# A change to a kernel

A Trainium2 kernel in Tile. Each change is traced through the code before it is run; then its result is given, and at the end why.

## The reference

~~~python
import jax, jax.numpy as jnp
from jax import lax
import numpy as np
D_MODEL = 1024
BATCH = 1
SEQ = 1024
DEPTH = 1
DEC_BATCH = 8
DEC_SEQ = 8
PAST_LEN = 8192
PAGE_SIZE = 128
N_META = 16
D_CONV = D_MODEL
D_POOL = D_MODEL
CONV_WIDTH = 31
POOL_WINDOWS = (2, 4, 8, 16)
N_POOL_GROUPS = len(POOL_WINDOWS)
POOL_GROUP = D_POOL // N_POOL_GROUPS
POOL_MAX = max(POOL_WINDOWS)
CONV_BUF = CONV_WIDTH - 1
POOL_BUF = POOL_MAX - 1
RMS_EPS = 1e-6
LN_EPS = 1e-5
SPLITS = (D_CONV, D_CONV, D_CONV, D_POOL, D_POOL, D_MODEL, D_MODEL)
D_IN = sum(SPLITS)
kernel_name = "gated_conformer_conv_multiscale_pool_decoder_step"
def rmsnorm(x, g):
    xf = x.astype(jnp.float32)
    y = xf * lax.rsqrt(jnp.mean(xf * xf, axis=-1, keepdims=True) + RMS_EPS)
    return (y * g.astype(jnp.float32)).astype(x.dtype)
def layernorm(x, g, b):
    xf = x.astype(jnp.float32)
    mu = jnp.mean(xf, axis=-1, keepdims=True)
    var = jnp.mean(jnp.square(xf - mu), axis=-1, keepdims=True)
    y = (xf - mu) * lax.rsqrt(var + LN_EPS)
    return (y * g.astype(jnp.float32) + b.astype(jnp.float32)).astype(x.dtype)
def causal_depthwise_conv(u, buf, w, b):
    ext = jnp.concatenate([buf.astype(u.dtype), u], axis=1)
    y = lax.conv_general_dilated(ext, w[:, None, :].astype(u.dtype), window_strides=(1,), padding='VALID',
                                 dimension_numbers=('NWC', 'WIO', 'NWC'), feature_group_count=u.shape[-1])
    return y + b.astype(u.dtype), ext[:, -CONV_BUF:]
def multiscale_pool(u, buf, start_pos):
    T = u.shape[1]
    ext = jnp.concatenate([buf.astype(u.dtype), u], axis=1)
    cs = jnp.cumsum(ext.astype(jnp.float32), axis=1)
    cs = jnp.pad(cs, ((0, 0), (1, 0), (0, 0)))
    hi = cs[:, POOL_BUF + 1:POOL_BUF + 1 + T]
    pos = start_pos + jnp.arange(T)
    outs = []
    for g, w in enumerate(POOL_WINDOWS):
        sl = slice(g * POOL_GROUP, (g + 1) * POOL_GROUP)
        lo = cs[:, POOL_BUF + 1 - w:POOL_BUF + 1 - w + T, sl]
        cnt = jnp.minimum(w, pos + 1).astype(jnp.float32)[None, :, None]
        outs.append((hi[..., sl] - lo) / cnt)
    mean = jnp.concatenate(outs, axis=-1)
    return (mean - u.astype(jnp.float32)).astype(u.dtype), ext[:, -POOL_BUF:]
def mixer_layer(x, buf_conv, buf_pool, start_pos, norm_g, w_in, conv_w, conv_b, ln_g, ln_b,
                w_conv_out, w_pool_mix, pool_scale, w_pool_out, w_out):
    h = rmsnorm(x, norm_g)
    z = jnp.einsum('btd,de->bte', h, w_in)
    idx = np.cumsum(SPLITS)[:-1].tolist()
    a_val, a_gate, a_silu, p_in, p_silu, g_a, g_b = jnp.split(z, idx, axis=-1)
    u = a_val * jax.nn.sigmoid(a_gate)
    c, new_conv = causal_depthwise_conv(u, buf_conv, conv_w, conv_b)
    c = jax.nn.silu(layernorm(c, ln_g, ln_b)) * jax.nn.silu(a_silu)
    br_a = jnp.einsum('btc,cd->btd', c, w_conv_out)
    pooled, new_pool = multiscale_pool(p_in, buf_pool, start_pos)
    B_, T_ = pooled.shape[:2]
    pg = pooled.reshape(B_, T_, N_POOL_GROUPS, POOL_GROUP)
    q = jnp.einsum('btgc,gce->btge', pg, w_pool_mix).reshape(B_, T_, D_POOL)
    q = q * pool_scale * jax.nn.silu(p_silu)
    br_b = jnp.einsum('btc,cd->btd', q, w_pool_out)
    merged = jax.nn.sigmoid(g_a) * br_a + jax.nn.sigmoid(g_b) * br_b
    return x + jnp.einsum('btd,de->bte', merged, w_out), new_conv, new_pool
def run_trunk(x, bufs_conv, bufs_pool, start_pos, norm_g, w_in, conv_w, conv_b, ln_g, ln_b,
              w_conv_out, w_pool_mix, pool_scale, w_pool_out, w_out, final_g):
    new_c, new_p = [], []
    for l in range(DEPTH):
        x, nc, npool = mixer_layer(x, bufs_conv[l], bufs_pool[l], start_pos, norm_g[l], w_in[l], conv_w[l],
                                   conv_b[l], ln_g[l], ln_b[l], w_conv_out[l], w_pool_mix[l], pool_scale[l],
                                   w_pool_out[l], w_out[l])
        new_c.append(nc)
        new_p.append(npool)
    return rmsnorm(x, final_g), jnp.stack(new_c), jnp.stack(new_p)
def setup_inputs(seed: int = 0) -> dict:
    key = jax.random.key(seed)
    ks = jax.random.split(key, 20)
    f32 = jnp.float32
    nrm = lambda k, s, sc: jax.random.normal(k, s, f32) * sc
    return {
        'x_prompt': nrm(ks[0], (BATCH, SEQ, D_MODEL), 1.0),
        'x_sample': nrm(ks[1], (DEC_BATCH, DEC_SEQ, D_MODEL), 1.0),
        'state_conv': nrm(ks[2], (DEPTH, DEC_BATCH, CONV_BUF, D_CONV), 0.5),
        'state_pool': nrm(ks[3], (DEPTH, DEC_BATCH, POOL_BUF, D_POOL), 1.0),
        'meta_tokens': nrm(ks[4], (N_META, D_MODEL), 1.0),
        'norm_g': 1.0 + nrm(ks[5], (DEPTH, D_MODEL), 0.1),
        'w_in': nrm(ks[6], (DEPTH, D_MODEL, D_IN), D_MODEL ** -0.5),
        'conv_w': nrm(ks[7], (DEPTH, CONV_WIDTH, D_CONV), CONV_WIDTH ** -0.5),
        'conv_b': nrm(ks[8], (DEPTH, D_CONV), 0.01),
        'ln_g': 1.0 + nrm(ks[9], (DEPTH, D_CONV), 0.1),
        'ln_b': nrm(ks[10], (DEPTH, D_CONV), 0.01),
        'w_conv_out': nrm(ks[11], (DEPTH, D_CONV, D_MODEL), D_CONV ** -0.5),
        'w_pool_mix': nrm(ks[12], (DEPTH, N_POOL_GROUPS, POOL_GROUP, POOL_GROUP), POOL_GROUP ** -0.5),
        'pool_scale': 1.0 + nrm(ks[13], (DEPTH, D_POOL), 0.1),
        'w_pool_out': nrm(ks[14], (DEPTH, D_POOL, D_MODEL), D_POOL ** -0.5),
        'w_out': nrm(ks[15], (DEPTH, D_MODEL, D_MODEL), D_MODEL ** -0.5),
        'final_g': 1.0 + nrm(ks[16], (D_MODEL,), 0.1),
    }
def reference(x_prompt, x_sample, state_conv, state_pool, meta_tokens, norm_g, w_in, conv_w, conv_b,
              ln_g, ln_b, w_conv_out, w_pool_mix, pool_scale, w_pool_out, w_out, final_g):
    B = x_prompt.shape[0]
    meta = jnp.broadcast_to(meta_tokens.astype(x_prompt.dtype)[None], (B, N_META, D_MODEL))
    xp = jnp.concatenate([meta, x_prompt], axis=1)
    zc = jnp.zeros((DEPTH, B, CONV_BUF, D_CONV), x_prompt.dtype)
    zp = jnp.zeros((DEPTH, B, POOL_BUF, D_POOL), x_prompt.dtype)
    yp, new_state_conv_prompt, new_state_pool_prompt = run_trunk(
        xp, zc, zp, 0, norm_g, w_in, conv_w, conv_b, ln_g, ln_b, w_conv_out, w_pool_mix,
        pool_scale, w_pool_out, w_out, final_g)
    y_prompt = yp[:, N_META:]
    y_sample, new_state_conv_sample, new_state_pool_sample = run_trunk(
        x_sample, state_conv, state_pool, PAST_LEN, norm_g, w_in, conv_w, conv_b, ln_g, ln_b,
        w_conv_out, w_pool_mix, pool_scale, w_pool_out, w_out, final_g)
    return (y_prompt, y_sample, new_state_conv_prompt, new_state_pool_prompt,
            new_state_conv_sample, new_state_pool_sample)
_drawn_inputs = setup_inputs
def setup_inputs(seed=0):
    import zlib
    import numpy as np
    out = dict(_drawn_inputs(seed))
    spreads = {}
    factors = {'conv_b': 8.0, 'ln_b': 30.904}
    for name, (base, spread) in spreads.items():
        noise = np.random.default_rng([zlib.crc32(name.encode()), seed]).standard_normal(out[name].shape)
        drawn = base * np.exp(spread * noise) if base else spread * noise
        out[name] = __import__('jax').numpy.asarray(drawn.astype(out[name].dtype))
    for name, factor in factors.items():
        out[name] = (out[name] * factor).astype(out[name].dtype)
    return out
~~~

## The kernel

This version passes the check below. Parts that the changes do not touch are left out, as marked.

~~~python
from collections import deque
from contextlib import ExitStack
import concourse.bass as bass
import concourse.tile as tile
from concourse import mybir
from concourse._compat import with_exitstack
F32 = mybir.dt.float32
F32R = mybir.dt.float32r
AF = mybir.ActivationFunctionType
ALU = mybir.AluOpType
AX = mybir.AxisListType
P = 128
D = 1024
NK = D // P
NQ = NK // 2
META = 16
SEQ = 1024
TP = META + SEQ
DB, DS = 8, 8
TS = DB * DS
TALL = TP + TS
N1 = TALL // 3
T2 = TALL - META
CW = 31
CB = CW - 1
PB = 15
HM, HP, HS = META // 2, SEQ // 2, TS // 2
HT = HM + HP + HS
H2 = HP + HS
UNITS1 = ((0, HT // 2), (HT // 2, HT))
UNITS2 = ((HM, HM + H2 // 2), (HM + H2 // 2, HT))
UNITS3 = ((0, H2 // 2), (H2 // 2, H2))
ES = CB + DS
PS = PB + DS
WINDOWS = (2, 4, 8, 16)
RMS_EPS = 1e-6
LN_EPS = 1e-5
NSLOT, NWS, NOP, NZ = 34, 10, 6, 11
WARM = 8
NX = 6
BLOCKS = "g0 v0 p6 p7 g1 v1"
ORDER = "g1 v1 g2 v2 g3 v3 q0 q1 q2 q3 b0 b1 b2 b3 a0 a1 a2 a3 s0 s1 s2 s3"
LEAD_LOAD, LEAD_SUM, LEAD_SPLIT = 8, 5, 4
T_PRODUCT = 3.0
ON_DVE = ("q4",)
def t_op(n):
    return 0.22 + n / 960
VG, GG, SG, PG, PSG, GAG, GBG = (8 * i for i in range(7))
OFF_NG, OFF_CB, OFF_LG, OFF_LB, OFF_PS, OFF_CW = 0, 8, 16, 24, 32, 40
NPAR = 40 + NK * CW
# ... lines 51 to 72 left out
):
    nc = tc.nc
    act, dve, pe, pool, sp = nc.scalar, nc.vector, nc.tensor, nc.gpsimd, nc.sync
    const = ctx.enter_context(tc.tile_pool(name="const", bufs=1))
    wp = ctx.enter_context(tc.tile_pool(name="wp", bufs=1))
    sl = ctx.enter_context(tc.tile_pool(name="sl", bufs=NSLOT))
    sm = ctx.enter_context(tc.tile_pool(name="sm", bufs=2))
    dram = ctx.enter_context(tc.tile_pool(name="dram", bufs=1, space=bass.MemoryType.DRAM))
    ps2 = ctx.enter_context(tc.tile_pool(name="ps2", bufs=4, space=bass.MemoryType.PSUM))
    def slot(name, shape=(T2,), dt=F32):
        return sl.tile([P, *shape], dt, tag="slot", name=name, bufs=NSLOT)
    def bank2(name):
        return ps2.tile([P, 2, 512], F32, tag="bank2", name=name, bufs=4)
    ctx.enter_context(tc.manual_schedule(engines={e.engine for e in (act, dve, pe, pool, sp)}))
    pv = const.tile([P, NPAR], F32, name="pv")
    ones32 = slot("ones32", (P,))
    ones = const.tile([P, P], F32R, name="ones")
    pool.memset(ones32, 1.0 / D)
    pool.tensor_copy(ones, ones32)
    def col(off, i):
        return pv[:, off + i : off + i + 1]
    def split(dst_h, dst_l, src):
        act.copy(dst_h, src)
        dve.tensor_tensor(dst_l, src, dst_h.bitcast(F32), ALU.subtract)
    def split_dma(dst_h, dst_l, src):
        act.copy(dst_h, src)
        act.mul(dst_l, dst_h.bitcast(F32), -1.0)
        pool.dma_start(out=dst_l, in_=src, accum_op=ALU.add)
    def half_raw(name):
        return wp.tile([P, NQ, P], F32, tag="ws", name=name, bufs=NWS)
    def op_tile(name, shape):
        return wp.tile([P, *shape], F32R, tag="wop", name=name, bufs=NOP)
    def half(name, n=HT, dt=F32):
        return wp.tile([P, n], dt, tag="z", name=name, bufs=NZ, padded_shape=[P, HT])
    def half2(name, n):
        return half(name, n).rearrange("p (a b) -> p a b", a=2)
    def v3(ap, n):
        return ap.rearrange("p (a b) -> p a b", b=n)
    def gemm(out, w, xs, units, ks, first, last):
        for k in ks:
            for i, (a, b) in enumerate(((0, 0), (0, 1), (1, 0))):
                for u, (lo, hi) in enumerate(units):
                    pe.matmul(
                        out[:, u, : hi - lo],
                        w(k, a),
                        xs(k, b)[:, lo:hi],
                        start=first and k == ks[0] and i == 0,
                        stop=last and k == ks[-1] and i == 2,
                        skip_group_check=True,
                    )
    due = []
    clock = {"pe": 0.0, "dve": 0.0, "step": 0}
    def defer(steps, run):
        due.append((clock["step"] + steps, run))
    def step(us):
        clock["step"] += 1
        clock["pe"] += us
        for x in [x for x in due if x[0] <= clock["step"]]:
            due.remove(x)
            x[1]()
    def refine(r, a, t):
        dve.tensor_tensor(t, r, r, ALU.mult)
        dve.scalar_tensor_tensor(t, t, -0.5, a, ALU.mult, ALU.mult)
        dve.scalar_tensor_tensor(r, t, 1.5, r, ALU.add, ALU.mult)
    def totals(s, n, name):
        return total_products(total_parts(s, n, name), n, name)
    def total_parts(s, n, name):
        hl = [slot(f"sum{x}_{name}", (2, n), F32R) for x in "hl"]
        split(hl[0], hl[1], s)
        return hl
# ... lines 143 to 156 left out
        act.activation(r, r, AF.Exp, scale=-0.5)
# ... lines 158 to 164 left out
    def scale_x(k, h, c):
        src = xs[k][:, h, c]
        hi, lo = xg[h][k][:, 0, c], xg[h][k][:, 1, c]
        act.mul(hi, src, col(OFF_NG, k))
        dve.scalar_tensor_tensor(lo, src, col(OFF_NG, k), hi.bitcast(F32), ALU.mult, ALU.subtract)
    warm = bank2("warm")
    for _ in range(WARM):
        pe.matmul(warm[:, 0, :P], ones32, ones32, start=True, stop=True)
    NF = 4
    d_raw = dram.tile([NK, P, 2, HT], F32, name="d_raw")
# ... lines 175 to 181 left out
    def raw_part(i, lo, hi):
        return w_raw[i][lo // NQ][:, lo % NQ : (hi - 1) % NQ + 1]
    def load_first(i, lo, hi):
        sp.dma_start(out=raw_part(i, lo, hi), in_=w_in[PG + i][:, lo:hi])
    def split_first(i, lo, hi):
        split(ws[i][0][:, lo:hi], ws[i][1][:, lo:hi], raw_part(i, lo, hi))
    def load_x(k, h, c):
        sp.dma_start(out=xs[k][:, h, c], in_=xT[k, :, h * HT + c.start : h * HT + c.stop])
# ... lines 190 to 204 left out
    def keep_raw(j, h, ps):
        z = half(f"rawp{j}{h}")
        act.copy(v3(z, HT // 2), ps[:, :, : HT // 2])
        act.dma_start(out=d_raw[j][:, h], in_=z)
    def plain(out, w, h, ks):
        gemm(
            out,
            lambda k, s: w[s][:, k],
            lambda k, s: xg[h][k][:, s],
            UNITS1,
            ks,
            ks[0] == 0,
            ks[-1] == NK - 1,
        )
# ... lines 219 to 237 left out
    def squares(ks):
        for k in ks:
            if k == 0:
                act.activation(xsum, xs[0], AF.Square)
            else:
                sq = slot(f"xsq{k}", (2, HT))
                act.activation(sq, xs[k], AF.Square)
                dve.tensor_tensor(xsum, xsum, sq, ALU.add)
# ... lines 246 to 249 left out
        ps = bank2(f"pp{i}0")
# ... lines 251 to 255 left out
    def plain1(i):
        outs[i] = bank2(f"pp{i}1")
        plain(outs[i], ws[i], 1, every)
    plain1(0)
# ... lines 260 to 262 left out
    hx = [[], []]
    def split_x(h, ks, how):
        for k in ks:
            t = slot(f"hx{h}{k}", (2, HT), F32R)
            how(t[:, 0], t[:, 1], xs[k][:, h])
            hx[h].append(t)
    def norm_x(ks):
        for k in ks:
            dve.scalar_tensor_tensor(xs[k], xs[k], col(OFF_NG, k), rms, ALU.mult, ALU.mult)
            split_x(0, (k,), split)
    plain1(1)
    keep_raw(1, 1, outs[1])
    plain1(2)
    norm_x((0,))
    keep_raw(2, 1, outs[2])
    norm_x((1, 2, 3))
    plain1(3)
    keep_raw(3, 1, outs[3])
# ... lines 281 to 283 left out
    norm_x((7,))
    split_x(1, (0, 1), split)
    plain1(5)
    keep_raw(5, 1, outs[5])
    split_x(1, (2, 3, 4, 5, 6, 7), split)
    todo = deque()
    def spend(n, count=1):
        clock["dve"] += count * t_op(n)
    def push(group, soon=False):
        todo.insert(1 if soon and todo else len(todo), deque(group))
    def fill(until=None):
        while todo and (until is None or clock["dve"] < until):
            if not todo[0]:
                todo.popleft()
                continue
            cost, run = todo[0].popleft()
            clock["dve"] += cost
            run()
    class Block:
        def __init__(self, src, name):
            self.name, self.src = name, src
        def load(self):
            self.raw = [half_raw(f"raw{b}_{self.name}") for b in range(2)]
            for b in range(2):
                sp.dma_start(out=self.raw[b], in_=self.src[:, b * NQ : (b + 1) * NQ])
        def split(self, how=split_dma):
            self.op = []
            for b in range(2):
                o = op_tile(f"w{b}_{self.name}", (2, NQ, P))
                how(o[:, 0], o[:, 1], self.raw[b])
                self.op.append(o)
        def __call__(self, k, s):
            return self.op[k // NQ][:, s, k % NQ]
    class Weights:
        def __init__(self, src, name):
            self.name = name
            a, b, c, d = (x[:, i * NQ : (i + 1) * NQ] for x in src for i in range(2))
            self.src = {"a": ("a", a), "q3": ("c", c), "q2": ("d", d), "b": ("b", b)}
            self.raw, self.op = {}, {}
        def load(self, what):
            if what in self.src:
                key, src = self.src[what]
                self.raw[key] = half_raw(f"{key}_{self.name}")
                sp.dma_start(out=self.raw[key], in_=src)
        def sum(self, what):
            sums = {"q3": (("q3", "a", "c"),), "q2": (("q1", "c", "d"), ("q2", "q1", "a")), "q4": (("q4", "q2", "b"),)}
            for key, x, y in sums.get(what, ()):
                self.raw[key] = half_raw(f"{key}_{self.name}")
                dve.tensor_tensor(self.raw[key], self.raw[x], self.raw[y], ALU.add)
                spend(512)
        def split(self, what):
            o = op_tile(f"wo{what}_{self.name}", (2, NQ, P))
            if what in ON_DVE:
                split(o[:, 0], o[:, 1], self.raw[what])
                spend(512)
            else:
                split_dma(o[:, 0], o[:, 1], self.raw[what])
            self.op[what] = o
    queue = []
    def prepare(t):
        for lead, f in (
            (LEAD_LOAD, Weights.load),
            (LEAD_SUM, Weights.sum),
            (LEAD_SPLIT, Weights.split),
        ):
            if 0 <= t + lead < len(queue):
                w, what = queue[t + lead]
                f(w, what)
    def product(out, w, t, units, first, last):
        prepare(clock["t"])
        gemm(out, lambda k, s: w[:, s, k], lambda k, s: t[k][:, s], units, tuple(range(NQ)), first, last)
        clock["t"] += 1
        step(T_PRODUCT)
    def seven(w, units, put):
        n = units[0][1] - units[0][0]
        name = w.name
        def product_of(out, what, t, first, last):
            product(out, w.op.pop(what), t_ops[t], units, first, last)
        def keep(what):
            z = half2(f"{what}_{name}", 2 * n)
            act.copy(z, x[:, :, :n])
            return z
        x = bank2(f"px_{name}")
        product_of(x, "a", "11", True, False)
        yield
        v = bank2(f"pv_{name}")
        product_of(v, "q3", "T3", True, False)
        yield
        y = bank2(f"py_{name}")
        act.copy(y[:, :, :n], x[:, :, :n])
        fill(clock["pe"])
        product_of(x, "q2", "T2", False, False)
        c2 = keep("c2")
        fill(clock["pe"])
        product_of(y, "b", "21", False, True)
        put(0, 0, y[:, :, :n])
        fill(clock["pe"])
        product_of(x, "q1", "T1", False, False)
        c4 = keep("c4")
        fill(clock["pe"])
        yield
        fill(clock["pe"] - t_op(2 * n))
        dve.scalar_tensor_tensor(c4, v[:, :, :n], -1.0, c4, ALU.mult, ALU.subtract)
        spend(2 * n)
        product_of(x, "q4", "22", False, True)
        put(0, 1, x[:, :, :n])
        yield
        fill(clock["pe"])
        product_of(v, "d", "T4", False, True)
        put(1, 1, c4)
        yield
        dve.scalar_tensor_tensor(c2, v[:, :, :n], -1.0, c2, ALU.mult, ALU.subtract)
        spend(2 * n)
        put(1, 0, c2)
        fill(clock["pe"])
    d_pool, d_q, d_sga, d_sgb, d_sa, d_c, d_tb = (
        dram.tile([NK, P, 2, H2], F32, name=f"d_{x}") for x in ("pool", "q", "sga", "sgb", "sa", "c", "tb")
    )
    st = ctx.enter_context(tc.tile_pool(name="st", bufs=2))
    def parts(z):
        return z[:, :HM], z[:, HM : HM + HP], z[:, HM + HP :]
    def parts4(z):
        return z[:, :HM], z[:, HM : HM + HP], v3(z[:, HM + HP :], DS)
    lraw = {}
    def pool_load(j):
        if j < NK:
            lraw[j] = [half(f"lraw{j}{h}") for h in range(2)]
            for h in range(2):
                sp.dma_start(out=lraw[j][h], in_=d_raw[j][:, h])
            lraw[j].append(st.tile([P, DB, PB], F32, tag="pst", name=f"pst{j}", bufs=3))
            sp.dma_start(out=lraw[j][2], in_=spool[j])
    def pool_work(j):
        w = WINDOWS[j // 2]
        cur = []
        def start():
            e = slot(f"pe{j}", (TP,))
            es = st.tile([P, DB, PS], F32, tag="pes", name=f"pes{j}", bufs=2)
            cur.extend((e, es, e, es))
            stage = lraw[j][2]
            for h in range(2):
                dst = (
                    e[:, h * HM : (h + 1) * HM],
                    e[:, META + h * HP : META + (h + 1) * HP],
                    es[:, h * DB // 2 : (h + 1) * DB // 2, PB:],
                )
                for o, r, f in zip(dst, parts4(lraw[j][h]), parts4(rms[:, h])):
                    if j < NX:
                        dve.tensor_tensor(o, r, f, ALU.mult)
                    else:
                        dve.tensor_copy(o, r)
            pool.tensor_copy(es[:, :, :PB], stage)
            pool.tensor_copy(stage, es[:, :, DS:])
            defer(2, lambda: sp.dma_start(out=o_pp[j], in_=e[:, TP - PB : TP]))
            defer(1, lambda: sp.dma_start(out=o_ps[j], in_=stage))
        def window(d):
            lo = 2 * d - 1
            s, ss = cur[2:]
            cur[2] = slot(f"pw{j}_{d}", (TP,))
            cur[3] = st.tile([P, DB, PS], F32, tag="pws", name=f"pws{j}_{d}")
            dve.tensor_tensor(cur[2][:, lo:], s[:, lo:], s[:, lo - d : TP - d], ALU.add)
            dve.tensor_tensor(cur[3][:, :, lo:], ss[:, :, lo:], ss[:, :, lo - d : PS - d], ALU.add)
        def last():
            e, es, s, ss = cur
            o = slot(f"pool{j}", (2, H2))
            dve.scalar_tensor_tensor(
                o[:, :, :HP], v3(s[:, META:], HP), 1.0 / w, v3(e[:, META:], HP), ALU.mult, ALU.subtract
            )
            for h in range(2):
                c = slice(h * DB // 2, (h + 1) * DB // 2)
                dve.scalar_tensor_tensor(
                    v3(o[:, h, HP:], DS), ss[:, c, PB:], 1.0 / w, es[:, c, PB:], ALU.mult, ALU.subtract
                )
            defer(1, lambda: sp.dma_start(out=d_pool[j], in_=o))
        work = [(0.0, lambda: pool_load(j + 1)), (2 * (t_op(HP) + 0.5), start)]
        d = 1
        while d < w:
            work.append((t_op(TP) + t_op(DB * PS), lambda d=d: window(d)))
            d *= 2
        work.append((t_op(SEQ) + t_op(TS), last))
        return work
    def flat(z):
        return z.rearrange("p a b -> p (a b)")
    def gate_pair(i, base, name, func, dst, keep=None, n=H2):
        def put(b, h, z):
            o = z
            if not b:
                o = half2(f"z{name}{i}{b}{h}", n)
            act.activation(o, z, func)
            if keep is None:
                act.dma_start(out=dst[2 * i + b][:, h], in_=flat(o))
            else:
                keep[2 * i + b, h] = flat(o)
        return [(w_in[base + 2 * i], w_in[base + 2 * i + 1], f"{name}{i}", UNITS2 if n == H2 else UNITS1, put)]
    glu_gate, pool_gate = {}, {}
    def value_pair(i):
        def put(b, h, z):
            glu(2 * i + b, h, glu_gate.pop((2 * i + b, h)), z)
            if (b, h) in ((0, 1), (1, 0)):
                Conv(2 * i + b)
        return [(w_in[VG + 2 * i], w_in[VG + 2 * i + 1], f"v{i}", UNITS1, put)]
    csum = []
    d_e = dram.tile([NK, P, CB + TP], F32, name="d_e")
    d_es = dram.tile([NK, P, DB, DS], F32, name="d_es")
    zeros = const.tile([P, CB], F32, name="zeros")
    pool.memset(zeros, 0.0)
    for i in range(NK):
        sp.dma_start(out=d_e[i][:, :CB], in_=zeros)
    class Conv:
        fetched, keep = [], False
        def __init__(self, i):
            self.i = i
            work = [(t_op(SEQ) if k else 0.75, lambda k=k: self.taps(k)) for k in range(CW)]
            work.insert(20, (0.0, self.join))
            work.insert(0, (0.0, self.sample_load))
            work += [(1.5, lambda b=b: self.sample(b)) for b in range(0, DB, 2)]
            push(work + [(0.0, self.store)])
            chunks.append(self)
            Conv.more()
        @staticmethod
        def more():
            for x in chunks:
                if len(Conv.fetched) < 2 and not hasattr(x, "e"):
                    Conv.fetched.append(x)
                    x.fetch()
        def fetch(self):
            i = self.i
            e = self.e = slot(f"ce{i}", (CB + TP,))
            sp.dma_start(out=e, in_=d_e[i])
            defer(3, lambda: sp.dma_start(out=o_cp[i], in_=e[:, TP : TP + CB]))
        def sample_load(self):
            i = self.i
            self.state = st.tile([P, DB, CB], F32, tag="cst", name=f"cst{i}", bufs=1)
            self.new = st.tile([P, DB, DS], F32, tag="csn", name=f"csn{i}", bufs=1)
            sp.dma_start(out=self.state, in_=sconv[i])
            sp.dma_start(out=self.new, in_=d_es[i])
        def join(self):
            i, state = self.i, self.state
            es = self.es = st.tile([P, DB, ES], F32, tag="ces", name=f"ces{i}", bufs=1)
            pool.tensor_copy(es[:, :, :CB], state)
            pool.tensor_copy(es[:, :, CB:], self.new)
            pool.tensor_copy(state, es[:, :, DS:])
            defer(1, lambda: sp.dma_start(out=o_cs[i], in_=state))
        def taps(self, k):
            i = self.i
            wk = col(OFF_CW, i * CW + k)
            s = v3(self.e[:, META + k : TP + k], HP)
            if k == 0:
                self.c = slot(f"c{i}", (2, H2))
            c = self.c[:, :, :HP]
            if k == 0:
                dve.tensor_scalar(c, s, wk, col(OFF_CB, i), ALU.mult, ALU.add)
            else:
                dve.scalar_tensor_tensor(c, s, wk, c, ALU.mult, ALU.add)
        def sample(self, b):
            i = self.i
            wk = pv[:, OFF_CW + i * CW : OFF_CW + (i + 1) * CW].unsqueeze(1).to_broadcast([P, DS, CW])
            tap = half(f"tap{i}{b}", 2 * DS * CW).rearrange("p (b t k) -> p b t k", b=2, t=DS)
            for b2 in range(2):
                src = self.es[:, b + b2, : DS + CW - 1]
                win = bass.AP(src.tensor, src.offset, [src.ap[0], [1, DS], [1, CW]])
                dve.tensor_tensor(tap[:, b2], win, wk, ALU.mult)
            cs = self.c[:, :, HP:]
            o = cs[:, b // 4, b % 4 * DS : (b % 4 + 2) * DS]
            dve.tensor_reduce(o, tap.rearrange("p b t k -> p (b t) k"), AX.X, ALU.add)
            if b == DB - 2:
                dve.tensor_scalar(cs, cs, col(OFF_CB, i), None, ALU.add)
        def store(self):
            Conv.fetched.remove(self)
            Conv.more()
            self.stored = not Conv.keep
            if self.stored:
                defer(2, self.put)
        def put(self):
            c = self.__dict__.pop("c")
            sp.dma_start(out=d_c[self.i], in_=c)
            if not csum:
                csum.append(dram.tile([P, 2, H2], F32, name="d_csum"))
                sp.dma_start(out=csum[0], in_=c)
            else:
                pool.dma_start(out=csum[0], in_=c, accum_op=ALU.add)
    chunks = []
    def glu(i, h, z, ps):
        dve.tensor_tensor(v3(z, HT // 2), ps, v3(z, HT // 2), ALU.mult)
        spend(HT)
        m, p, s = parts4(z)
        def out():
            lo = CB + META + h * HP
            sp.dma_start(out=d_e[i][:, lo : lo + HP], in_=p)
            sp.dma_start(out=d_e[i][:, CB + h * HM : CB + (h + 1) * HM], in_=m)
            sp.dma_start(out=d_es[i][:, h * DB // 2 : (h + 1) * DB // 2], in_=s)
        defer(1, out)
    sg = {}
    def put_block(kind, i, h, ps):
        if kind == "p":
            z = half(f"zp{i}{h}")
            act.copy(v3(z, HT // 2), ps)
            act.dma_start(out=d_raw[i][:, h], in_=z)
        elif kind == "g":
            sg[h] = half(f"zg{i}{h}")
            act.activation(v3(sg[h], HT // 2), ps, AF.Sigmoid)
        else:
            glu(i, h, sg.pop(h), ps)
    base = {"p": PG, "g": GG, "v": VG}
    blocks = [(b[0], int(b[1])) for b in BLOCKS.split()]
    ops = [Block(w_in[base[kind] + i], f"{kind}{i}") for kind, i in blocks]
    ops[0].load()
    ops[1].load()
    ops[0].split(split)
    t_ops = {"11": hx[0][:NQ], "21": hx[0][NQ:], "22": hx[1][NQ:]}
    def make_t(k, how):
        xa, xb = xs[k], xs[NQ + k]
        s3, s1, s2, s4 = (half(f"ts{i}{k}") for i in (3, 1, 2, 4))
        dve.tensor_tensor(s3, xb[:, 1], xa[:, 1], ALU.subtract)
        dve.tensor_tensor(s1, xa[:, 0], xa[:, 1], ALU.subtract)
        dve.scalar_tensor_tensor(s2, s1, -1.0, xb[:, 1], ALU.mult, ALU.subtract)
        dve.scalar_tensor_tensor(s4, s2, -1.0, xb[:, 0], ALU.mult, ALU.subtract)
        spend(HT, 4)
        for name, src in (("T3", s3), ("T2", s2), ("T1", s1), ("T4", s4)):
            t = slot(f"t{name}{k}", (2, HT), F32R)
            t_ops.setdefault(name, []).append(t)
            how(t[:, 0], t[:, 1], src)
    steps = {
        "g": lambda i: gate_pair(i, GG, "g", AF.Sigmoid, None, glu_gate, HT),
        "v": value_pair,
        "q": lambda i: gate_pair(i, PSG, "q", AF.Silu, None, pool_gate),
# ... lines 609 to 618 left out
    for n, (w, _) in enumerate(pairs):
# ... lines 620 to 622 left out
        queue += [(w, x) for x in ("q4", "d")]
    def of_half(t):
        return v3(t, H2 // 2)
    def fetch_half(src, h, name):
        t = half(f"{name}{h}", H2)
        sp.dma_start(out=t, in_=src[:, h])
        return t
    def gemm_half(name, w, xs, h, nk):
        ps = bank2(f"{name}{h}")
        gemm(ps, w, lambda k, s: xs[k][h][:, s], UNITS3, tuple(range(nk)), True, True)
        return ps[:, :, : H2 // 2]
    def operand(name, src, how):
        o = slot(name, (2, H2), F32R)
        how(o[:, 0], o[:, 1], src)
        return o
    class Mix:
        def __init__(self, g):
            self.g = g
            self.raw, self.x = {}, {}
        def load(self, h):
            for k in range(2):
                self.raw[k, h] = fetch_half(d_pool[2 * self.g + k], h, f"lp{2 * self.g + k}")
        def load_w(self):
            g = self.g
            self.wraw = half_raw(f"mraw{g}")
            sp.dma_start(out=self.wraw.rearrange("p k c -> p (k c)"), in_=w_mix[g].rearrange("p k c -> p (k c)"))
        def split_w(self):
            self.w = op_tile(f"m{self.g}", (2, 2, 2 * P))
            split(self.w[:, 0], self.w[:, 1], self.wraw.rearrange("p (k a) c -> p k (a c)", k=2))
            spend(512)
            del self.wraw
        def split(self, h):
            for k in range(2):
                self.x[k, h] = operand(f"px{2 * self.g + k}{h}", self.raw.pop((k, h)), split)
                spend(H2)
        def part(self, h, i):
            j = 2 * self.g + i
            ps = gemm_half(
                f"pmix{j}",
                lambda k, s: self.w[:, s, k, i * P : (i + 1) * P],
                [{h: self.x[k, h]} for k in range(2)],
                h,
                2,
            )
            step(1.5)
            return j, h, ps
        def gate(self, j, h, ps):
            z = pool_gate.pop((j, h))
            dve.scalar_tensor_tensor(of_half(z), ps, col(OFF_PS, j), of_half(z), ALU.mult, ALU.mult)
            spend(H2)
            defer(1, lambda: sp.dma_start(out=d_q[j][:, h], in_=z))
    po = [Block(w_po[d], f"po{d}") for d in range(NK)]
    co = [Block(w_co[d], f"co{d}") for d in range(NK)]
    pool_load(0)
    for j in range(NX):
        push(pool_work(j))
    for n, (kind, i) in enumerate(blocks):
        left = len(blocks) - n
        if n + 2 < len(blocks):
            ops[n + 2].load()
        if n + 1 < len(blocks):
            ops[n + 1].split(split)
            spend(512, 2)
        if left in (3, 2):
            make_t(3 - left, split_dma)
        if left == 1:
            for t in range(-LEAD_LOAD, -LEAD_SPLIT):
                prepare(t)
        for h in (0, 1) if left > 1 else (1, 0):
            ps = bank2(f"p{kind}{i}{h}")
            gemm(ps, ops[n], lambda k, s: hx[h][k][:, s], UNITS1, every, True, True)
            put_block(kind, i, h, ps[:, :, : HT // 2])
            step(2 * T_PRODUCT)
            if left == 1:
                for t in (-4, -3) if h else (-2, -1):
                    prepare(t)
                if h:
                    make_t(2, split)
                    make_t(3, split)
            if left > 1:
                fill(clock["pe"])
        if kind == "p":
            push(pool_work(i), soon=False)
        if kind == "v":
            Conv(i)
    clock["t"] = 0
    names = ORDER.split()
    first_q = names.index("q0")
    q, qraw = [], {}
    def load_q(j):
        qraw[j] = [fetch_half(d_q[j], h, f"lq{j}") for h in range(2)]
    def split_q(j):
        q.append([operand(f"q{j}{h}", z, split) for h, z in enumerate(qraw.pop(j))])
        spend(H2, 2)
    cur = pairs[0][1]
    next(cur), next(cur)
    after = iter(())
    mix = None
    for n in range(len(pairs)):
        nxt = pairs[n + 1][1] if n + 1 < len(pairs) else iter(())
        if mix:
            mix.split(0)
            mix.split_w()
            mix.load(1)
        if n + 1 == len(pairs):
            for j, t in enumerate((1, 1, 2, 2, 3, 4, 5, 5)):
                if j > 1:
                    defer(t - 2, lambda j=j: load_q(j)) if t > 2 else load_q(j)
                defer(t, lambda j=j: split_q(j))
            defer(1, po[0].load)
            defer(3, po[1].load)
            defer(5, lambda: po[0].split(split))
        next(after, None)
# ... lines 736 to 745 left out
        if 0 <= n - first_q < 4:
            coming = Mix(n - first_q)
            coming.load(0)
            coming.load_w()
        else:
            coming = None
        if n + 2 == len(pairs):
            load_q(0)
            load_q(1)
        next(cur)
        tail = mix.part(1, 1) if mix else None
        next(nxt, None)
        if tail:
            mix.gate(*tail)
        mix = coming
        after, cur = cur, nxt
    next(after, None)
    Conv.keep = True
    conv, cx, lsa, norm = {}, [], {}, {}
    def load_sa(i):
        if i < NK:
            lsa[i] = [fetch_half(d_sa[i], h, f"lsa{i}") for h in range(2)]
    def load_conv(lo, hi):
        for i in range(lo, hi):
            if getattr(chunks[i], "stored", False):
                conv[i] = slot(f"lc{i}", (2, H2))
                sp.dma_start(out=conv[i], in_=d_c[i])
    def load_sum():
        norm["sum"] = slot("lcsum", (2, H2))
        sp.dma_start(out=norm["sum"], in_=csum[0])
    def sum_rest(i):
        if not chunks[i].stored:
            conv[i] = chunks[i].c
            dve.tensor_tensor(norm["sum"], norm["sum"], conv[i], ALU.add)
    def begin_totals(key, name, work):
        parts_ = total_parts(norm[key], H2, name)
        def run():
            norm[name] = total_products(parts_, H2, name)
            push(work)
        defer(1, run)
    def centre(i):
        if i < NK:
            dve.tensor_tensor(conv[i], conv[i], norm["mean"], ALU.subtract)
            norm[i] = slot("vsum" if i == 0 else f"csq{i}", (2, H2))
            act.activation(norm[i], conv[i], AF.Square)
        if i > 1:
            dve.tensor_tensor(norm[0], norm[0], norm.pop(i - 1), ALU.add)
    def root():
        norm["rstd"] = inv_root(norm["var"], H2, LN_EPS, "c")
        load_sa(0)
        load_sa(1)
    def branch_a(i):
        load_sa(i + 2)
        cx.append([])
        dve.tensor_tensor(conv[i], conv[i], norm["rstd"], ALU.mult)
        act.activation(conv[i], conv[i], AF.Silu, bias=col(OFF_LB, i), scale=col(OFF_LG, i))
        for h in range(2):
            dve.tensor_tensor(conv[i][:, h], conv[i][:, h], lsa[i][h], ALU.mult)
            cx[i].append(operand(f"cx{i}{h}", conv[i][:, h], split))
    finish_a = [(5.0, root)] + [(5.2, lambda i=i: branch_a(i)) for i in range(NK)]
    squares_ = [(2.7, lambda i=i: centre(i)) for i in range(NK + 1)]
    squares_.append((1.3, lambda: begin_totals(0, "var", finish_a)))
    push([(1.3, lambda i=i: sum_rest(i)) for i in range(NK)] + [(1.3, lambda: begin_totals("sum", "mean", squares_))])
    for d in range(NK):
        (po + co)[d + 2].load()
        lb = [fetch_half(d_sgb[d], h, f"lb{d}") for h in range(2)]
        (po + co)[d + 1].split(split)
        spend(512, 2)
        for h in range(2):
            ps = gemm_half(f"ppo{d}", po[d], q, h, NK)
            dve.tensor_tensor(of_half(lb[h]), ps, of_half(lb[h]), ALU.mult)
            spend(H2)
            defer(1, lambda d=d, h=h, z=lb[h]: sp.dma_start(out=d_tb[d][:, h], in_=z))
            step(2 * T_PRODUCT)
            if d == 0:
                load_conv(h * 4, h * 4 + 4)
                if h:
                    load_sum()
            else:
                fill(clock["pe"])
    while todo or due:
        fill()
        step(0.0)
    mx = []
    wo = {}
    ltb, lga = {}, {}
    def load_merge(d):
        ltb[d] = [fetch_half(d_tb[d], h, f"ltb{d}") for h in range(2)]
        lga[d] = [fetch_half(d_sga[d], h, f"lga{d}") for h in range(2)]
    def load_wo(k, tiles):
        wo[k] = []
        for n in range(2):
            raw = half_raw(f"rawo{k}{n}").rearrange("p a b -> p (a b)")
            sp.dma_start(out=raw, in_=w_out[k][:, n * 512 : (n + 1) * 512])
            t = tiles(n)
            split(t[0], t[1], raw)
            wo[k].append(t)
    def wo_op(k):
        def tiles(n):
            o = op_tile(f"wo{k}{n}", (2, 512))
            return o[:, 0], o[:, 1]
        return tiles
    def wo_slot(k):
        def tiles(n):
            o = slot(f"wo{k}{n}", (2, 512), F32R)
            return o[:, 0], o[:, 1]
        return tiles
    def wo_ws(k):
        def tiles(n):
            return [
                wp.tile([P, 512], F32R, tag="ws", name=f"wo{k}{n}{s}", bufs=NWS) for s in "hl"
            ]
        return tiles
    load_merge(0)
    for d in range(NK):
        if d + 1 < NK:
            load_merge(d + 1)
        if d + 2 < NK:
            co[d + 2].load()
        if d + 1 < NK:
            co[d + 1].split(split)
        if d == 6:
            load_wo(0, wo_ws(0))
        if d == 7:
            load_wo(1, wo_op(1))
        mx.append([])
        for h in range(2):
            ps = gemm_half(f"pco{d}", co[d], cx, h, NK)
            ga = lga[d][h]
            dve.tensor_tensor(of_half(ga), ps, of_half(ga), ALU.mult)
            dve.tensor_tensor(ga, ga, ltb[d][h], ALU.add)
            mx[d].append(operand(f"mx{d}{h}", ga, split))
            step(6.0)
            if d == 7 and h == 0:
                for k in range(2, 6):
                    load_wo(k, wo_slot(k))
    for k in range(6, NK):
        load_wo(k, wo_slot(k))
    fgb = slot("fgb", (D,))
    sp.dma_start(out=fgb, in_=fg.to_broadcast([P, D]))
    def finish(xr, halves_, dst, name):
        s4 = sm.tile([P, 5], F32, tag="s4", name=f"s4_{name}")
# ... lines 888 to 890 left out
        for ns, add in halves_:
# ... lines 892 to 902 left out
        for ns, _ in halves_:
# ... lines 904 to 917 left out
    def prompt_tile(i, parts_):
        lo = i % 4 * P
        xr = slot(f"xr{i}", (D,))
        sp.dma_start(out=xr, in_=xres[i * P : i * P + P])
        h, l = (lambda k, s=s: mx[k][i // 4][:, s, lo : lo + P] for s in range(2))
        def part(ns):
            def add():
                ps = bank2(f"pwo{i}_{ns[0]}")
                project(ps, ((h, 0), (h, 1), (l, 0)), ns)
                c = slice(ns[0] * 512, ns[-1] * 512 + 512)
                dve.tensor_tensor(v3(xr[:, c], 512), ps[:, : len(ns)], v3(xr[:, c], 512), ALU.add)
            return ns, add
# ... lines 930 to 936 left out
    def sample_tile():
        xr = slot("xrs", (D,))
        sp.dma_start(out=xr[:TS], in_=xres[SEQ:])
        low = slot("low", (D,))
        hl = lambda k: both[:, k * P : (k + 1) * P]
        def add():
            ps = bank2("pwos")
            project(ps, ((hl, 0), (hl, 1)), range(2))
            act.copy(v3(low[:TS], 512), ps[TS:])
            dve.tensor_tensor(v3(xr[:TS], 512), ps[:TS], v3(xr[:TS], 512), ALU.add)
            dve.tensor_tensor(xr[:TS], xr[:TS], low[:TS], ALU.add)
# ... lines 948 to 952 left out
_INS = ["xT", "xres", "sconv", "spool", "par", "fg", "idn", "w_in", "w_co", "w_mix", "w_po", "w_out"]
_OUTS = [(SEQ, D), (TS, D), (NK, P, CB), (NK, P, PB), (NK, P, DB, CB), (NK, P, DB, PB)]
def kernel(**inputs):
# ... lines 956 to 958 left out
    g = {k: np.asarray(v) for k, v in inputs.items()}
    def blocks(w):
        return np.ascontiguousarray(w.reshape(NK, P, -1, P).transpose(2, 1, 0, 3))
    def cols(v):
        return v.reshape(NK, P).T
# ... lines 964 to 1001 left out
    for name in _INS:
        a = data[name]
        arrays[f"in_{name}"] = a
        args.append(nc.dram_tensor(f"in_{name}", a.shape, mybir.dt.from_np(a.dtype), kind="ExternalInput").ap())
    for i, shape in enumerate(_OUTS):
        args.append(nc.dram_tensor(f"out_{i}", shape, F32, kind="ExternalOutput").ap())
# ... lines 1008 to 1020 left out
~~~

## The check

Each version is built for the chip and then run in the instruction-level simulator with its race detector on. The run must end, and the outputs must be finite and agree with the reference within bounds. A version can fail by a data race, a semaphore race, a deadlock, NaN or inf, wrong values, a read of memory that it has not written, or a refusal by the build. The simulator fills memory that was never written with NaN and refuses most reads of bytes that still belong to an earlier tile. Tile gives a tile its slot at its first write; tiles of one tag take their slots in the order in which the code first writes them, while other ready work may be reordered; a deadlock over slots is found when the kernel is built.

## Change 1, to the kernel above

~~~diff
--- before.py
+++ after.py
@@ -41,7 +41,7 @@
 BLOCKS = "g0 v0 p6 p7 g1 v1"
 ORDER = "g1 v1 g2 v2 g3 v3 q0 q1 q2 q3 b0 b1 b2 b3 a0 a1 a2 a3 s0 s1 s2 s3"
 LEAD_LOAD, LEAD_SUM, LEAD_SPLIT = 8, 5, 4
-T_PRODUCT = 3.0
+T_PRODUCT, LAG = 3.0, 1.5
 ON_DVE = ("q4",)
 def t_op(n):
     return 0.22 + n / 960
@@ -266,11 +266,32 @@
             t = slot(f"hx{h}{k}", (2, HT), F32R)
             how(t[:, 0], t[:, 1], xs[k][:, h])
             hx[h].append(t)
+    class Block:
+        def __init__(self, src, name):
+            self.name, self.src = name, src
+        def load(self):
+            self.raw = [half_raw(f"raw{b}_{self.name}") for b in range(2)]
+            for b in range(2):
+                sp.dma_start(out=self.raw[b], in_=self.src[:, b * NQ : (b + 1) * NQ])
+        def split(self, how=split_dma):
+            self.op = []
+            for b in range(2):
+                o = op_tile(f"w{b}_{self.name}", (2, NQ, P))
+                how(o[:, 0], o[:, 1], self.raw[b])
+                self.op.append(o)
+        def __call__(self, k, s):
+            return self.op[k // NQ][:, s, k % NQ]
+    base = {"p": PG, "g": GG, "v": VG}
+    blocks = [(b[0], int(b[1])) for b in BLOCKS.split()]
+    ops = [Block(w_in[base[kind] + i], f"{kind}{i}") for kind, i in blocks]
     def norm_x(ks):
         for k in ks:
             dve.scalar_tensor_tensor(xs[k], xs[k], col(OFF_NG, k), rms, ALU.mult, ALU.mult)
             split_x(0, (k,), split)
     plain1(1)
+    ops[0].load()
+    ops[0].split(split)
+    ops[1].load()
     keep_raw(1, 1, outs[1])
     plain1(2)
     norm_x((0,))
@@ -292,28 +313,13 @@
     def push(group, soon=False):
         todo.insert(1 if soon and todo else len(todo), deque(group))
     def fill(until=None):
-        while todo and (until is None or clock["dve"] < until):
+        while todo and (until is None or clock["dve"] < until + LAG):
             if not todo[0]:
                 todo.popleft()
                 continue
             cost, run = todo[0].popleft()
             clock["dve"] += cost
             run()
-    class Block:
-        def __init__(self, src, name):
-            self.name, self.src = name, src
-        def load(self):
-            self.raw = [half_raw(f"raw{b}_{self.name}") for b in range(2)]
-            for b in range(2):
-                sp.dma_start(out=self.raw[b], in_=self.src[:, b * NQ : (b + 1) * NQ])
-        def split(self, how=split_dma):
-            self.op = []
-            for b in range(2):
-                o = op_tile(f"w{b}_{self.name}", (2, NQ, P))
-                how(o[:, 0], o[:, 1], self.raw[b])
-                self.op.append(o)
-        def __call__(self, k, s):
-            return self.op[k // NQ][:, s, k % NQ]
     class Weights:
         def __init__(self, src, name):
             self.name = name
@@ -371,13 +377,14 @@
         yield
         y = bank2(f"py_{name}")
         act.copy(y[:, :, :n], x[:, :, :n])
+        yield
         fill(clock["pe"])
         product_of(x, "q2", "T2", False, False)
         c2 = keep("c2")
         fill(clock["pe"])
         product_of(y, "b", "21", False, True)
+        fill(clock["pe"])
         put(0, 0, y[:, :, :n])
-        fill(clock["pe"])
         product_of(x, "q1", "T1", False, False)
         c4 = keep("c4")
         fill(clock["pe"])
@@ -386,12 +393,13 @@
         dve.scalar_tensor_tensor(c4, v[:, :, :n], -1.0, c4, ALU.mult, ALU.subtract)
         spend(2 * n)
         product_of(x, "q4", "22", False, True)
+        fill(clock["pe"])
         put(0, 1, x[:, :, :n])
         yield
-        fill(clock["pe"])
         product_of(v, "d", "T4", False, True)
         put(1, 1, c4)
         yield
+        fill(clock["pe"] - T_PRODUCT)
         dve.scalar_tensor_tensor(c2, v[:, :, :n], -1.0, c2, ALU.mult, ALU.subtract)
         spend(2 * n)
         put(1, 0, c2)
@@ -492,9 +500,9 @@
         fetched, keep = [], False
         def __init__(self, i):
             self.i = i
-            work = [(t_op(SEQ) if k else 0.75, lambda k=k: self.taps(k)) for k in range(CW)]
+            work = [(t_op(SEQ), lambda k=k: self.taps(k)) for k in range(1, CW)]
             work.insert(20, (0.0, self.join))
-            work.insert(0, (0.0, self.sample_load))
+            work.insert(0, (0.0, self.begin))
             work += [(1.5, lambda b=b: self.sample(b)) for b in range(0, DB, 2)]
             push(work + [(0.0, self.store)])
             chunks.append(self)
@@ -510,6 +518,13 @@
             e = self.e = slot(f"ce{i}", (CB + TP,))
             sp.dma_start(out=e, in_=d_e[i])
             defer(3, lambda: sp.dma_start(out=o_cp[i], in_=e[:, TP : TP + CB]))
+        def begin(self):
+            i = self.i
+            if hasattr(self, "c") or not hasattr(self, "e"):
+                return
+            self.c = slot(f"c{i}", (2, H2))
+            s = v3(self.e[:, META : TP], HP)
+            act.activation(self.c[:, :, :HP], s, AF.Identity, bias=col(OFF_CB, i), scale=col(OFF_CW, i * CW))
         def sample_load(self):
             i = self.i
             self.state = st.tile([P, DB, CB], F32, tag="cst", name=f"cst{i}", bufs=1)
@@ -527,15 +542,14 @@
             i = self.i
             wk = col(OFF_CW, i * CW + k)
             s = v3(self.e[:, META + k : TP + k], HP)
-            if k == 0:
-                self.c = slot(f"c{i}", (2, H2))
             c = self.c[:, :, :HP]
-            if k == 0:
-                dve.tensor_scalar(c, s, wk, col(OFF_CB, i), ALU.mult, ALU.add)
-            else:
-                dve.scalar_tensor_tensor(c, s, wk, c, ALU.mult, ALU.add)
+            dve.scalar_tensor_tensor(c, s, wk, c, ALU.mult, ALU.add)
+            if k == 1:
+                self.sample_load()
         def sample(self, b):
             i = self.i
+            if b == 0 and self is not chunks[-1]:
+                chunks[chunks.index(self) + 1].begin()
             wk = pv[:, OFF_CW + i * CW : OFF_CW + (i + 1) * CW].unsqueeze(1).to_broadcast([P, DS, CW])
             tap = half(f"tap{i}{b}", 2 * DS * CW).rearrange("p (b t k) -> p b t k", b=2, t=DS)
             for b2 in range(2):
@@ -583,12 +597,6 @@
             act.activation(v3(sg[h], HT // 2), ps, AF.Sigmoid)
         else:
             glu(i, h, sg.pop(h), ps)
-    base = {"p": PG, "g": GG, "v": VG}
-    blocks = [(b[0], int(b[1])) for b in BLOCKS.split()]
-    ops = [Block(w_in[base[kind] + i], f"{kind}{i}") for kind, i in blocks]
-    ops[0].load()
-    ops[1].load()
-    ops[0].split(split)
     t_ops = {"11": hx[0][:NQ], "21": hx[0][NQ:], "22": hx[1][NQ:]}
     def make_t(k, how):
         xa, xb = xs[k], xs[NQ + k]
@@ -668,6 +676,7 @@
             return j, h, ps
         def gate(self, j, h, ps):
             z = pool_gate.pop((j, h))
+            fill(clock["pe"])
             dve.scalar_tensor_tensor(of_half(z), ps, col(OFF_PS, j), of_half(z), ALU.mult, ALU.mult)
             spend(H2)
             defer(1, lambda: sp.dma_start(out=d_q[j][:, h], in_=z))
@@ -691,8 +700,10 @@
         for h in (0, 1) if left > 1 else (1, 0):
             ps = bank2(f"p{kind}{i}{h}")
             gemm(ps, ops[n], lambda k, s: hx[h][k][:, s], UNITS1, every, True, True)
+            step(2 * T_PRODUCT)
+            if kind == "v":
+                fill(clock["pe"])
             put_block(kind, i, h, ps[:, :, : HT // 2])
-            step(2 * T_PRODUCT)
             if left == 1:
                 for t in (-4, -3) if h else (-2, -1):
                     prepare(t)
@@ -715,7 +726,7 @@
         q.append([operand(f"q{j}{h}", z, split) for h, z in enumerate(qraw.pop(j))])
         spend(H2, 2)
     cur = pairs[0][1]
-    next(cur), next(cur)
+    next(cur), next(cur), next(cur)
     after = iter(())
     mix = None
     for n in range(len(pairs)):
@@ -757,6 +768,7 @@
         next(nxt, None)
         if tail:
             mix.gate(*tail)
+        next(nxt, None)
         mix = coming
         after, cur = cur, nxt
     next(after, None)
@@ -806,23 +818,28 @@
     squares_ = [(2.7, lambda i=i: centre(i)) for i in range(NK + 1)]
     squares_.append((1.3, lambda: begin_totals(0, "var", finish_a)))
     push([(1.3, lambda i=i: sum_rest(i)) for i in range(NK)] + [(1.3, lambda: begin_totals("sum", "mean", squares_))])
+    lb = {}
+    def load_lb(d):
+        if d < NK:
+            lb[d] = [fetch_half(d_sgb[d], h, f"lb{d}") for h in range(2)]
+    load_lb(0)
     for d in range(NK):
         (po + co)[d + 2].load()
-        lb = [fetch_half(d_sgb[d], h, f"lb{d}") for h in range(2)]
-        (po + co)[d + 1].split(split)
-        spend(512, 2)
+        load_lb(d + 1)
+        (po + co)[d + 1].split(split_dma)
         for h in range(2):
             ps = gemm_half(f"ppo{d}", po[d], q, h, NK)
-            dve.tensor_tensor(of_half(lb[h]), ps, of_half(lb[h]), ALU.mult)
+            step(2 * T_PRODUCT)
+            if d < 2:
+                load_conv(d * 4 + h * 2, d * 4 + h * 2 + 2)
+            if d == 2 and h == 0:
+                load_sum()
+            if d > 0:
+                fill(clock["pe"])
+            z = lb[d][h]
+            dve.tensor_tensor(of_half(z), ps, of_half(z), ALU.mult)
             spend(H2)
-            defer(1, lambda d=d, h=h, z=lb[h]: sp.dma_start(out=d_tb[d][:, h], in_=z))
-            step(2 * T_PRODUCT)
-            if d == 0:
-                load_conv(h * 4, h * 4 + 4)
-                if h:
-                    load_sum()
-            else:
-                fill(clock["pe"])
+            defer(1, lambda d=d, h=h, z=z: sp.dma_start(out=d_tb[d][:, h], in_=z))
     while todo or due:
         fill()
         step(0.0)
@@ -869,8 +886,16 @@
         if d == 7:
             load_wo(1, wo_op(1))
         mx.append([])
+        if d == 0:
+            early = {(d, h): bank2(f"pco{d}{h}") for d in range(2) for h in range(2)}
+            for k in range(NK):
+                for (d_, h), ps in early.items():
+                    gemm(ps, co[d_], lambda k, s: cx[k][h][:, s], UNITS3, (k,), k == 0, k == NK - 1)
         for h in range(2):
-            ps = gemm_half(f"pco{d}", co[d], cx, h, NK)
+            if d < 2:
+                ps = early[d, h][:, :, : H2 // 2]
+            else:
+                ps = gemm_half(f"pco{d}", co[d], cx, h, NK)
             ga = lga[d][h]
             dve.tensor_tensor(of_half(ga), ps, of_half(ga), ALU.mult)
             dve.tensor_tensor(ga, ga, ltb[d][h], ALU.add)
~~~

### Trace

1. Hunks in order.
- `LAG = 1.5` joins `T_PRODUCT`.
- `Block`, `base`, `blocks` and `ops` move up. `ops[0].load()`, `ops[0].split(split)` and `ops[1].load()` now follow `plain1(1)`; tags "ws" and "wop".
- `fill` runs to `until + LAG`.
- `seven` gains a yield after `act.copy(y…)`, and its fills move; tag "bank2".
- `Conv`: tap 0 becomes a ScalarE `Identity` in `begin`, which may run early for the next chunk; `sample_load` moves to k == 1; tags "slot", "cst", "csn".
- `gate` gets a fill first.
- In the block loop `step(2 * T_PRODUCT)` moves from after `put_block` to before it, with a fill for kind "v".
- Three `next(cur)` at the start, one more `next(nxt, None)` per pair.
- The `po` loop: `lb` prefetched (tag "z"), `split_dma`, step before the multiply, `load_conv` and `load_sum` later.
- The `co` loop: d = 0 and 1 use four `bank2` tiles opened together.

2. LAG with `until=None`: does `None + 1.5` get evaluated? `until is None or …` short-circuits, so no.

3. The moved `Block`: are its names bound? `half_raw`, `op_tile`, `split_dma`, `w_in`, PG, GG and VG all stand above. `ops[0].split(split)` needs two "wop" tiles, and the loads four "ws" tiles. Which tiles held those slots before is in left-out lines 175 to 181, so that slot order is not judged here.

4. Yields of `seven`: after "a", after "q3", after the y copy, after "q1", after "q4", after "d". The start advances `cur` three times, to the y copy. The printed loop gives `nxt` one more call than before, matching the one added yield. The remaining calls are in left-out lines 736 to 745, unchanged. At the new y copy the live pairs of banks are v of `cur`, and x and v of `nxt`; x and y of `cur` have been read by `put(0, 1, …)` and `put(0, 0, …)`, and the mix tail by `mix.gate`. That makes 3 + 1 = 4 tiles against bufs=4, and the fourth slot's readers are all issued earlier. It fits.

5. `begin`: is ScalarE allowed these operands? Scale and bias are [P, 1] columns of `pv`, source and output are SBUF. As the Trainium skill's ScalarE page on activation LUTs states, ACTIVATE forms func(scale·in + bias) with per-partition pointers allowed. The values equal the old tap 0 up to rounding. `self.c` is set before k = 1 reads it, provided `self.e` exists. At a chunk's own turn the previous chunk has been removed by `store`, which calls `Conv.more()`, and so `e` exists.

6. Now the block loop, which decides when the DMA of a GLU result is issued. The lines are:
`step(2 * T_PRODUCT)`, `if kind == "v": fill(clock["pe"])`, `put_block(kind, i, h, …)`.
`put_block` for "v" calls `glu`, which ends in `defer(1, out)`. `out` issues the writes of `d_e[i]` and `d_es[i]`. `defer` appends `(clock["step"] + 1, run)`, and only `step` empties `due`.

7. By hand for block n = 1, "v0", left = 5, h in (0, 1). Let the count before the block be s.
- h = 0: step gives s + 1; fill; `glu` registers out for h = 0, due at s + 2.
- h = 1: step gives s + 2 and runs out for h = 0: `d_e[0]` gets columns 46 to 557 (prompt half, lo = 30 + 16) and 30 to 37 (meta half). fill; `glu` registers out for h = 1, due at s + 3.
- At the end of each pass over h, `if left > 1: fill(clock["pe"])` issues work but never calls `step`.
- Then `if kind == "v": Conv(i)`.

8. Does `Conv(0)` read `d_e[0]` at once? Its `__init__` appends to `chunks` and calls `Conv.more()`. `Conv.fetched` is empty, so `len(Conv.fetched) < 2` holds and the chunk has no `e`; `x.fetch()` issues `sp.dma_start(out=e, in_=d_e[i])` immediately. The out for h = 1 is issued only at the first `step` of block "p6", which comes later in the program.

9. Could something else have written the h = 1 part? Writers of `d_e` are the zeros DMA into `[:, :CB]` and the two DMAs in `out`. For h = 1 these are columns 30 + 16 + 512 = 558 to 1069 and 38 to 45. At the fetch neither range has a writer. Could the dependency tracking pull the later write ahead? No: the read stands first in program order, so the later write is only ordered after it.

10. In the code before the change the order was `put_block`, then `step`, so the second step ran out for h = 1 before `Conv(0)`. The moved line removes exactly that step. The same holds for block "v1" with h in (1, 0): `Conv(1)` fetches with one entry in `fetched`, while out for h = 0 is still pending.

11. Where does it surface? `d_e` is a DRAM tile with no earlier contents, so the simulator holds NaN in the 520 unwritten columns. The DMA that fills `ce0` reads them. `begin` and the taps read `e` from column META = 16 on, and the source for tap k starts at 16 + k; its second half covers columns from 528 + k, so columns 558 onward are used. `defer(3, …)` also writes `e[:, TP : TP + CB]`, columns 1040 to 1069, to `o_cp[0]`; all 30 are in the missing range. The missing range is therefore meant for both the convolution and an output.

12. The remaining places, briefly. `d_es` is read by `sample_load` at k == 1, long after the pending step. In the `po` loop `load_sum` moves to d = 2 while fills begin at d = 1. The work left then is estimated at about 57 us: roughly 615 us of DVE cost against about 558 us of PE clock by the end of the pairs. About 22 us of it can be consumed by the end of d = 1, so `norm["sum"]` is not asked for early. "z" tiles: `lb` four or five, `lsa` four to six, never above 11 together. The early `pco` banks are four tiles of four, each with its own start flag at k == 0, in separate banks; the start clear of the Trainium skill's PSUM page covers only the bank written.

13. Weighing: the fetch of `d_e[0]` before the write of its second half is fixed by program order and happens on every schedule. The slot order of the moved prologue is only possible trouble and rests on unseen lines. The unwritten bytes are filled with NaN, and a DMA reads them, so NaN is expected. The forecast is NaN, with an explicit unwritten-read report as the nearest alternative.

Verdict before the run: it produces NaN or inf (chance of passing: 4 in 100).

### Result

The version produced NaN or inf.

~~~text
NonfiniteError: d_e_990 has 66560 nan elements, 48.598130841121495%
~~~

## Trying a fix

Steps 7 to 11 found it: the fetch reads 128 × 1070 elements of `d_e_990`, and 66560 = 128 × 520 are the missing columns. A repair must write before `Conv(i)` fetches. Calling `out()` inside `glu` also covers `value_pair`, where `Conv(2 * i + b)` equally follows a deferred write.

~~~diff
--- before.py
+++ after.py
@@ -586,5 +586,5 @@
             sp.dma_start(out=d_e[i][:, CB + h * HM : CB + (h + 1) * HM], in_=m)
             sp.dma_start(out=d_es[i][:, h * DB // 2 : (h + 1) * DB // 2], in_=s)
-        defer(1, out)
+        out()
     sg = {}
     def put_block(kind, i, h, ps):
~~~

Both halves of `d_e` and `d_es` are now written before `Conv` is constructed, whichever block or pair calls `glu`. The SP queue may wait on a multiply issued earlier in the program, which closes no cycle. The "z" tile is released no later than before, and the failing version already passed the build, so slots look safe. What remains is a second fault behind the NaN, such as wrong values from the left-out lines; that seems unlikely. Chance of passing: 87 in 100.

The patched version passed the check.

The pass confirms that no fetch reads an unwritten half of `d_e` any more; the patched version was not run on a chip. Calling `out()` inside `glu` cures the fault, since both halves are stored before `Conv` can fetch. It gives up the one-step deferral of every GLU store, so the SP queue can wait on the multiply. No run tested `value_pair` alone, so a need for the new order there is not proven.

## Why change 1 failed

This rule decides the case: a read of DRAM issued before the write gets no data from it, because dependency tracking orders the later write after the read. `defer` only registers work, and `step` alone issues it. In the kernel before the change, the `step(2 * T_PRODUCT)` after `put_block` stood between the last `glu` and `Conv(i)`. In `value_pair` there was no such step; likely `Conv.fetched` already held two chunks there.

The fault would also be met on a chip: the convolution and `o_cp` would take whatever DRAM held in the unwritten columns (not run).

The trace in hindsight. The forecast was right, and steps 6 to 10 decided it. The message names `d_e`, the source of the fetch, and not `ce0` or an output.

Steps 3 and 4 rest partly on left-out lines. Step 12's "roughly 615 us" is an estimate, partly on left-out lines, that the print does not confirm. The failing version had passed the build, which settles the doubts over a slot deadlock, but not the estimate. The patched version passed while keeping the moved prologue, the extra yield, the later `load_sum` and the four early `pco` tiles, which answers them for the checker, though not the estimate itself.

To carry over. When a call that flushes deferred work is moved across the code that registers it, list each immediate reader of the deferred stores and check that a flush still lies between registration and read.
